# A change to a kernel

A Trainium2 kernel in raw Bass. Each change is traced through the code before it is run; then its result is given, and at the end why.

## The inputs

From the reference program:

~~~python
D_MODEL = 1024
BATCH = 1
SEQ = 256
DEPTH = 2
HEAD_DIM = 64
N_HEADS = D_MODEL // HEAD_DIM
D_FF = 4 * D_MODEL
DECAY_LORA = 64
AAA_LORA = 64
GATE_LORA = 160
N_SHIFT_MIX = 6
BLOCK_Q = 128
N_A_LAYERS = DEPTH // 2
N_B_LAYERS = DEPTH - N_A_LAYERS
NORM_EPS = 1e-6
GN_EPS = 64e-5
N_MIXERS = 2
NEG = -1e30
D_FF_2 = 4 * D_MODEL
RET_HEADS = 4
RET_DK = D_MODEL // RET_HEADS
RET_DV = 2 * RET_DK
RET_CHUNK = 128
RET_THETA = 10000.0
RET_IN = 2 * RET_HEADS * RET_DK + 2 * RET_HEADS * RET_DV
MOBA_HEADS = 8
MOBA_DH = D_MODEL // MOBA_HEADS
MOBA_BLOCK = 256
MOBA_TOPK = 3
MOBA_QCHUNK = 8
ROPE_THETA = 500000.0
ROPE_DIM = MOBA_DH // 4
MOBA_IN = 3 * MOBA_HEADS * MOBA_DH
_drawn_inputs = setup_inputs
def setup_inputs(seed=0):
    out = dict(first_inputs(seed))
    for name, value in second_inputs(seed + 1).items():
        if name != "x":
            out[name + "_2"] = value
    return out
def setup_inputs(seed=0):
    import zlib
    import numpy as np
    out = dict(_drawn_inputs(seed))
    spreads = {}
    factors = {'rwkv_w1': 8.0,
     'rwkv_w2': 8.0,
     'rwkv_a0': 2.977,
     'rwkv_a1': 3.052,
     'rwkv_a2': 3.171,
     'rwkv_k_k': 4.025,
     'rwkv_lnx_w': 2.787,
     'rwkv_lnx_b': 5.155,
     'kv_norm_g': 2.99,
     'k_norm_g': 5.84,
     'attn_norm_g': 5.918,
     'q_norm_g': 6.089,
     'ln_mlp_post_1_2': 2.787,
     'ln_mix_post_1_2': 2.904}
    for name, (base, spread) in spreads.items():
        noise = np.random.default_rng([zlib.crc32(name.encode()), seed]).standard_normal(out[name].shape)
        drawn = base * np.exp(spread * noise) if base else spread * noise
        out[name] = __import__('jax').numpy.asarray(drawn.astype(out[name].dtype))
    for name, factor in factors.items():
        out[name] = (out[name] * factor).astype(out[name].dtype)
    return out
~~~

## The kernel

This version passes the check below. Parts that the changes do not touch are left out, as marked.

~~~python
from contextlib import ExitStack
import numpy as np
import concourse.bass as bass
from concourse import mybir
F32 = mybir.dt.float32
F32R = mybir.dt.float32r
ACT = mybir.ActivationFunctionType
ALU = mybir.AluOpType
AXX = mybir.AxisListType.X
P = 128
D = 1024
T = 256
FF = 4096
MT = T // P
KT = D // P
RAW_RING, SPLIT_RING = 4, 2
UK, UN = 4, 512
NH = 16
HD = 64
# ... lines 20 to 25 left out
GEMMS = [("k", 8, 2), ("v", 8, 2), ("r", 8, 2), ("rwo", 8, 2), ("mlp0", 0, 0),
         ("fk", 8, 2), ("fq", 8, 2), ("fv", 8, 2), ("fo", 8, 2), ("mlp1", 0, 0),
         ("rq", 8, 2), ("rk", 8, 2), ("rv", 8, 4), ("rg", 8, 4), ("reo", 16, 2), ("mlp2", 0, 0),
         ("mq", 8, 2), ("mk", 8, 2), ("mv", 8, 2), ("mo", 8, 2), ("mlp3", 0, 0)]
READER = {"r": "act", "k": "act", "v": "act", "rwo": "sum", "fk": "act", "fv": "act", "fq": "act",
# ... lines 31 to 50 left out
U0, CHUNK0, READ_COUNT, UNITS = plan()
# ... lines 52 to 55 left out
TURNS = [("rwkv", "rwkv_norm_g", 8, True, 0), ("rwo", None, 8, False, 0), ("mlp0", "mlp_norm_g0", 8, True, 0),
         ("kv", "kv_norm_g", 8, True, 0), ("attn", "attn_norm_g", 8, False, 1), ("fo", None, 8, False, 0),
# ... lines 58 to 60 left out
TI = {t[0]: i for i, t in enumerate(TURNS)}
# ... lines 62 to 71 left out
TURNED0, SPLIT0, NORM0 = turn_counts()
RESIDUALS = {"rwkv": 0, "mlp0": 4, "kv": 8, "mlp1": 12, "ret": 16, "mlp2": 20, "moba": 24, "mlp3": 28}
ROOTS = {"rwkv": 0, "kv": 1, "ret": 2, "moba": 3}
FEEDS = ("rwo", "mlp0", "kv", "attn", "mlp1", "ret", "mlp2", "moba", "mlp3")
def turn_bank(name, b):
    return (6, 7, 4, 5)[b] if name in FEEDS else 4 + b % 4
def constants():
# ... lines 79 to 94 left out
    c["head_spread"] = (i[:, None] == (32 * (h // 2 % 4) + 2 * (h // 8) + h % 2)[None, :]).astype(f)
# ... lines 96 to 118 left out
def build(nc, a, out):
    with ExitStack() as ctx:
        def sb(name, shape, dt=F32):
            return ctx.enter_context(nc.sbuf_tensor(name, shape, dt))
        def sem(name):
            return ctx.enter_context(nc.semaphore(name))
        X = sb("X", [P, MT, D])
        raw = sb("raw", [P, RAW_RING, UK, UN])
        whi = sb("whi", [P, SPLIT_RING, UK, UN], F32R)
# ... lines 128 to 133 stand in the diff
        small = sb("small", [P, 128])
        att_nmax = sb("att_nmax", [P, 4, MT])
        att_sum = sb("att_sum", [P, NH, MT])
        ret_sums = sb("ret_sums", [P, RET_H * MT])
        NA = 24320
        arena = sb("arena", [P, NA])
        psum = [ctx.enter_context(nc.psum_tensor(f"bank{i}", [P, 512], F32)) for i in range(8)]
# ... lines 141 to 197 left out
        YQS = [raw[:, 2, 0], raw[:, 2, 0]] + [at(10496, UN)] * 2
        LNROW = raw[:, 3].rearrange("p (i k) n -> p i (k n)", i=2)
        ones, mids = at(24064, P), small[:, 104:120].unsqueeze(2)
        SPREAD = at(23040, KT, P)
        fK, fKP, fV, fQ = at(0, KT, T), at(8240, NH, T), at(12336, MT, D), at(14384, KT, T)
        fSQ, negc, frn = at(16432, KT, T), at(18480, T), at(18736, T)
# ... lines 204 to 210 stand in the diff
        rQ, rK = at(1536, RET_H, 2, T), at(7168, RET_H, 2, T)
        rV, rG = at(9216, MT, 2 * D), at(13312, MT, 2 * D)
        rA, rB = [at(17408 + 512 * i, 2, T) for i in range(2)], [at(18432 + 512 * i, 2, T) for i in range(2)]
        rPT = [at(o, 384) for o in (19456, 19840, 17408, 17792)]
        RET_BANK = [4, 6, 0, 2]
        POST = at(20224, 2, D)
# ... lines 217 to 229 left out
        lnrow_in, fox_in, ret_in, moba_in = sem("lnrow_in"), sem("fox_in"), sem("ret_in"), sem("moba_in")
        post_in, out_done = sem("post_in"), sem("out_done")
        ss_done, ms_done, sd_done, rstd_done, xn_ready = (sem(n) for n in (
            "ss_done", "ms_done", "sd_done", "rstd_done", "xn_ready"))
# ... lines 234 to 244 left out
        lw_ready, centred, exps_ready, sq_ready, sums_ready, sums_ms, sums_sd, rn_ready, rn_spread, spread_read = (
            sem(n) for n in ("lw_ready", "centred", "exps_ready", "sq_ready", "sums_ready", "sums_ms", "sums_sd",
                             "rn_ready", "rn_spread", "spread_read"))
# ... lines 248 to 264 left out
        wf_hi, wf_lo, f_prod, f_z, f_abs, f_ln, negc_ready, zeroed, bias_in = (sem(n) for n in (
            "wf_hi", "wf_lo", "f_prod", "f_z", "f_abs", "f_ln", "negc_ready", "zeroed", "bias_in"))
# ... lines 267 to 320 left out
        def _(act):
            done = [0]
            def hi_unit(u):
# ... lines 324 to 326 left out
                act.activation(whi[:, u % SPLIT_RING], raw[:, u % RAW_RING], ACT.Copy).then_inc(hi_done, 1)
            def hi_upto(n):
                while done[0] < min(n, UNITS):
                    hi_unit(done[0])
                    done[0] += 1
# ... lines 332 to 341 left out
            def root(name):
                act.wait_ge(ms_done, ROOTS[name] + 1)
                act.activation(norm_sd, norm_v, ACT.Sqrt).then_inc(sd_done, 1)
            def norm_first():
# ... lines 346 to 348 left out
                act.wait_ge(rstd_done, 1)
                for f in range(2):
                    s = slice(f * UN, (f + 1) * UN)
                    act.activation(XN[:, 1, s], X[:, 1, s], ACT.Copy, scale=norm_rstd[:, 1:2]).then_inc(xn_act, 1)
            def fetch(func):
                act.activation(small[:, 0:1], eps_col, func)
            def turn_hi(name, banks=None):
                i = TI[name]
                _, g, kt, _, half = TURNS[i]
                for b in banks or range(kt // 2):
                    act.wait_ge(turned, TURNED0[i] + b + 1)
                    if name == "attn":
                        act.wait_ge(turned_lo, SPLIT0[TI["kv"]] + b + 1)
# ... lines 362 to 384 left out
            def by_token(dst, func=ACT.Copy):
                return lambda n, j, b: act.activation(dst[:, j, n * UN:(n + 1) * UN], b[:, :], func,
                                                      scale=norm_rstd[:, j:j + 1])
            def mlp(i, after):
                b, name, t0 = U0[f"mlp{i}"], f"mlp{i}", 4 * MLP_STEPS * i
                def low_half(t):
# ... lines 391 to 396 left out
                    act.activation(UPL[:, t % 4], psum[up_bank(t)][:, T:2 * T], ACT.Copy).then_inc(up_low, 1)
                def hidden_hi(t):
                    act.wait_ge(square_done, t0 + t + 1)
                    act.activation(XH[:, KT + t % 8], HID[:, t % 4], ACT.Copy).then_inc(h_hi, 1)
# ... lines 401 to 422 left out
            def post_norm(i, u_of, bank0):
                for n in range(2):
# ... lines 425 to 427 left out
                    for m in range(MT):
# ... lines 429 to 436 left out
                        if n:
                            act.wait_ge(pms_done, 2 * i + m + 1)
                            act.activation(post_sd[:, m:m + 1], post_ms[:, m:m + 1], ACT.Sqrt, scale=1.0 / D,
                                           bias=norm_w[:, m:m + 1] if i % 2 else eps_col).then_inc(psd_done, 1)
            def head_squares(i, src):
                act.activation(KKSQ if i == 0 else fSQ, src, ACT.Square).then_inc(sq_ready, 1)
            def head_roots(i):
                act.wait_ge(sums_ms, i + 1)
                r = rn if i == 0 else frn
                act.activation(r, r, ACT.Sqrt).then_inc(sums_sd, 1)
            def attention(a0, heads, L, E, PT, name):
                for h in range(heads + 1):
                    if h < heads:
# ... lines 450 to 452 left out
                        for m in range(MT):
                            c0, c1 = (0, P) if m == 0 else (P, 3 * P)
                            ins = act.activation(E[:, h % 2, c0:c1], L[:, h % 2, c0:c1], ACT.Exp,
                                                 bias=att_nmax[:, h % 4, m:m + 1],
# ... lines 457 to 460 left out
                    if h >= 1:
# ... lines 462 to 465 left out
                        act.activation(PT[:, g % 2], psum[2 + g % 2][:, 0:384], ACT.Copy).then_inc(pt_ready, 1)
# ... lines 467 to 476 left out
            for b in range(4):
# ... lines 478 to 480 left out
                act.activation(XH[:, 2 * b:2 * b + 2], XM[0][:, 2 * b:2 * b + 2], ACT.Copy).then_inc(first_hi, 1)
            def mix_to_hi(order, half):
                act.wait_ge(mixed, order)
                act.activation(XH[:, half * KT:(half + 1) * KT], XM[order % 2], ACT.Copy).then_inc(mix_hi, 1)
# ... lines 485 to 503 left out
            for q, (dst, bias) in enumerate(((sT, "w0"), (aT, "a0"))):
                for b in range(4):
                    act.wait_ge(lora2, 4 * q + b + 1)
                    for j in range(2):
                        ins = act.activation(dst[:, 2 * b + j], bank_kt(4 + b)[:, j], ACT.Sigmoid,
                                             bias=gain(bias, 2 * b + j))
                    ins.then_inc(lora2_read, 1)
                if q == 0:
                    act.wait_ge(lora2_read, 4)
                    act.wait_ge(mix_lo, 2)
                    act.activation(lwT, sT, ACT.Copy, scale=-float(np.exp(-0.5))).then_inc(lw_ready, 1)
            head_roots(0)
            hi_upto(U0["r"] + 1)
            act.wait_ge(centred, 1)
            act.activation(E1, Lx, ACT.Exp).then_inc(exps_ready, 1)
            act.activation(E2, Lx, ACT.Exp, scale=-1.0).then_inc(exps_ready, 1)
            act.activation(state_scale, state_scale, ACT.Exp).then_inc(scale_ready, 1)
            read_chunk("v", 1, by_token_plain(V))
            hi_upto(U0["r"] + 3)
            act.wait_ge(spread_read, 4)
            for b in range(4):
                act.wait_ge(lora2, 8 + b + 1)
                act.activation(G[:, b // 2, (b % 2) * UN:(b % 2 + 1) * UN], psum[4 + b][:, :], ACT.Copy)\
# ... lines 527 to 529 left out
            hi_upto(U0["r"] + 4)
            def corner(c):
                for f in range(2):
                    act.wait_ge(first_masked, 2 * c + f + 1)
                    act.activation(MB[:, f], psum[4 + f][:, :].rearrange("p (h s) -> p h s", h=KT), ACT.Copy)\
                        .then_inc(beta_ready, 1)
                for f in range(2):
                    act.wait_ge(corner_prod, 2 * c + f + 1)
                    act.activation(X2[0:HD, f], psum[f][0:HD, :].rearrange("p (h s) -> p h s", h=KT), ACT.Copy)\
# ... lines 539 to 543 left out
            def norm_root(r):
                act.wait_ge(gn_ms, r + 1)
                act.activation(gn_var, gn_var, ACT.Sqrt).then_inc(gn_sd, 1)
# ... lines 547 to 549 left out
            for c in range(2):
# ... lines 551 to 554 left out
                for i in range(5):
                    for f in range(2):
                        act.wait_ge(half_prod, 10 * c + 2 * i + f + 1)
                        act.activation(PM[c][:, f], psum[4 + f][:, :].rearrange("p (h s) -> p h s", h=KT), ACT.Copy)\
# ... lines 559 to 561 left out
                    if c == 0 and i == 4:
                        hi_upto(U0["rwo"] + 2)
# ... lines 564 to 567 left out
                for f in range(2):
                    act.wait_ge(p1_prod, 2 * c + f + 1)
                    act.activation(X2[HD:P, f], psum[4 + f][HD:P, :].rearrange("p (h s) -> p h s", h=KT), ACT.Copy)\
                        .then_inc(p1_ready, 1)
                for f in range(2):
                    act.wait_ge(doubled, 10 * c + 8 + f + 1)
                    act.activation(PM[c][HD:P, f], TT_[HD:P, f], ACT.Copy).then_inc(t22_ready, 1)
                for f in range(2):
                    act.wait_ge(t12_prod, 2 * c + f + 1)
                    act.activation(PM[c][0:HD, f], psum[6 + f][0:HD, :].rearrange("p (h s) -> p h s", h=KT),
                                   ACT.Copy, scale=-1.0).then_inc(t12_ready, 1)
                if c == 0:
                    act.wait_ge(bonus_sum, 1)
                    act.activation(rn, psum[7][:, 0:T], ACT.Copy).then_inc(bonus_copied, 1)
                for g in range(4):
                    G_ = 4 * c + g
                    act.wait_ge(rhs_prod, G_ + 1)
                    act.activation(SR[g % 2], psum[4][:, 0:256], ACT.Copy, scale=-1.0).then_inc(rhs_ready, 1)
                    if c == 0 and g == 0:
                        act.wait_ge(bonus_turned, 1)
                        for q in range(2):
                            act.activation(
                                bonus[:, q * NH:(q + 1) * NH].rearrange("p (b j f) -> p j b f", b=2, j=4),
                                psum[7][:, T + q * P:T + (q + 1) * P].rearrange("p (j w) -> p j w", j=4)[:, :, 0:4]
                                .rearrange("p j (b f) -> p j b f", b=2), ACT.Copy).then_inc(bonus_read, 1)
                    if c == 0:
                        act.wait_ge(keys_turned, g + 1)
                        act.activation(KB, psum[6][:, :].rearrange("p (h s) -> p h s", h=4), ACT.Copy)\
# ... lines 596 to 599 left out
                    act.activation(SA[g % 2], psum[4][:, 256:512], ACT.Copy).then_inc(sa_ready, 1)
                    act.wait_ge(y_prod, G_ + 1)
                    act.activation(Y[:, c, g * 256:(g + 1) * 256], psum[5][:, 0:256], ACT.Copy).then_inc(y_ready, 1)
# ... lines 603 to 608 left out
            hi_upto(U0["rwo"] + 3)
            turn_hi("rwo", (2, 3))
            hi_upto(U0["rwo"] + 4 + 1)
            turn_hi("mlp0", (0, 1))
            hi_upto(U0["rwo"] + 4 + 2)
            turn_hi("mlp0", (2, 3))
            mlp(0, "kv")
            turn_hi("kv", (2, 3))
            hi_upto(U0["fk"] + 3)
            turn_hi("attn")
            read_chunk("fk", 0, by_feature(fK))
            hi_upto(U0["fk"] + 4)
            for q in range(4):
                square("kv", q)
            hi_upto(U0["fk"] + 5)
            fetch(ACT.Sqrt)
            root("kv")
            read_chunk("fk", 1, by_feature(fK))
# ... lines 627 to 651 stand in the diff
            hi_upto(U0["fo"] + 4 + 1)
            turn_hi("mlp1", (0, 1))
            hi_upto(U0["fo"] + 4 + 2)
            turn_hi("mlp1", (2, 3))
            fetch(ACT.Sqrt)
            mlp(1, "ret")
# ... lines 658 to 663 left out
            hi_upto(U0["rv"])
            act.wait_ge(rstd_done, NORM0[TI["ret"]] + 1)
# ... lines 666 to 669 left out
            def head_rms(h):
# ... lines 671 to 675 left out
                act.activation(ret_sums[:, 2 * h:2 * h + 2], ret_sums[:, 2 * h:2 * h + 2], ACT.Sqrt).then_inc(ret_sd, 1)
            fetch(ACT.Sqrt)
            hi_upto(U0["reo"] + 2)
# ... lines 679 to 683 left out
            hi_upto(U0["reo"] + 3)
# ... lines 685 to 687 left out
            hi_upto(U0["mlp2"] + 2)
            turn_hi("mlp2", (2, 3))
            mlp(2, None)
            act.wait_ge(rstd_done, NORM0[TI["mlp2"]] + 1)
            post_norm(1, lambda n: U0["mlp2"] + MLP_UNITS - 1 + n, 2)
            turn_hi("moba", (0, 1))
            hi_upto(U0["mq"] + 2)
# ... lines 695 to 697 left out
            hi_upto(U0["mq"] + 3)
            root("moba")
            hi_upto(U0["mv"] + 2)
            act.wait_ge(rstd_done, NORM0[TI["moba"]] + 1)
            read_chunk("mv", 0, by_token(mV))
            fetch(ACT.Exp)
            read_chunk("mv", 1, by_token(mV))
            attention(NH, MOBA_H, mL, mE, mPT, "mo")
# ... lines 706 to 708 left out
            hi_upto(U0["mlp3"] + 2)
            turn_hi("mlp3", (2, 3))
            mlp(3, None)
            act.wait_ge(rstd_done, NORM0[TI["mlp3"]] + 1)
            post_norm(3, lambda n: U0["mlp3"] + MLP_UNITS - 1 + n, 2)
        @block.vector
        def _(dve):
            done = [0]
            steps = [0]
            def step(ins):
                steps[0] += 1
                ins.then_inc(dve_step, 1)
                dve.wait_ge(dve_step, steps[0])
            def lo_unit(u):
                dve.wait_ge(hi_done, u + 1)
                dve.tensor_tensor(wlo[:, u % SPLIT_RING], raw[:, u % RAW_RING],
                                  whi[:, u % SPLIT_RING].bitcast(F32), ALU.subtract).then_inc(lo_done, 1)
            def lo_upto(n):
                while done[0] < min(n, UNITS):
                    lo_unit(done[0])
                    done[0] += 1
            def stats(name):
                n = NORM0[TI[name]]
                dve.wait_ge(ss_done, 4 * (n + 1))
                step(dve.tensor_tensor(norm_ms, norm_ss[:, :, 0], norm_ss[:, :, 1], ALU.add))
                last = dve.tensor_scalar(norm_v, norm_ms, 1.0 / D, NORM_EPS, ALU.mult, ALU.add)
# ... lines 735 to 737 left out
                else:
                    step(last)
# ... lines 740 to 743 left out
                else:
                    if name == "kv":
# ... lines 746 to 748 left out
                last.then_inc(rstd_done, 1)
                dve.wait_ge(rstd_done, n + 1)
# ... lines 751 to 755 left out
            def turn_lo(name, banks=None):
                i = TI[name]
                _, g, kt, _, half = TURNS[i]
                for b in banks or range(kt // 2):
# ... lines 760 to 762 left out
                    if g is None:
                        dve.tensor_tensor(XL[:, k:k + 2], src, XH[:, k:k + 2].bitcast(F32), ALU.subtract)\
                            .then_inc(turned_lo, 1)
                        continue
                    for j in range(2):
                        ins = dve.scalar_tensor_tensor(XL[:, k + j], src[:, j], gain(g, 2 * b + j),
                                                       XH[:, k + j].bitcast(F32), ALU.mult, ALU.subtract)
                    ins.then_inc(turned_lo, 1)
            def residual_chunks(name, after):
                for n in range(2):
# ... lines 773 to 778 left out
                    for m in range(MT):
                        x = X[:, m, n * UN:(n + 1) * UN]
                        dve.tensor_tensor(x, x, psum[(g % 2) * 2 + m][:, :], ALU.add).then_inc(residual, 1)
            def mlp(i, after):
# ... lines 783 to 810 left out
                if after:
                    for n in range(2):
# ... lines 813 to 816 left out
                        for m in range(MT):
                            x = X[:, m, n * UN:(n + 1) * UN]
                            dve.scalar_tensor_tensor(x, psum[2 + 2 * n + m][:, :], norm_w[:, m:m + 1], x,
                                                     ALU.mult, ALU.add).then_inc(residual, 1)
# ... lines 821 to 845 left out
            def head_means(i, scale, eps):
                r, bank = (rn, 0) if i == 0 else (frn, 4)
                dve.wait_ge(sums_ready, i + 1)
                dve.tensor_scalar(r, psum[bank][:, 0:T], scale, eps, ALU.mult, ALU.add).then_inc(sums_ms, 1)
# ... lines 850 to 855 left out
            def head_sums(i, scale, eps):
                head_means(i, scale, eps)
                head_inverses(i)
# ... lines 859 to 871 left out
            def attention(a0, heads, scale, L, CAUSAL, dh, O, name):
                per = 512 // (MT * dh)
                for h in range(heads + 4):
                    if h < heads:
# ... lines 876 to 878 left out
                        dve.scalar_tensor_tensor(L[:, h % 2], psum[h % 2][:, 0:384], scale, CAUSAL,
                                                 ALU.mult, ALU.add).then_inc(masked, 1)
# ... lines 881 to 905 left out
            def mix_to_lo(j, order, half):
                dve.wait_ge(mix_hi, j)
                s = slice(half * KT, (half + 1) * KT)
                dve.tensor_tensor(XL[:, s], XM[order % 2], XH[:, s].bitcast(F32), ALU.subtract).then_inc(mix_lo, 1)
            def first_to_lo(b):
                dve.wait_ge(first_hi, b + 1)
                s = slice(2 * b, 2 * b + 2)
                dve.tensor_tensor(XL[:, s], XM[0][:, s], XH[:, s].bitcast(F32), ALU.subtract).then_inc(first_lo, 1)
# ... lines 914 to 958 left out
            dve.tensor_tensor(Lx, Lx, mids.broadcast_to((P, 2 * KT, LW)), ALU.subtract).then_inc(centred, 1)
# ... lines 960 to 962 left out
            for b in range(4):
                dve.wait_ge(rn_spread, b + 1)
                dve.tensor_tensor(kkT[:, b:KT:4], KKR[:, b:KT:4], bank_kt(4 + b), ALU.mult).then_inc(spread_read, 1)
            lo_upto(10)
            dve.wait_ge(spread_read, 4)
# ... lines 968 to 978 left out
            dve.scalar_tensor_tensor(kT, sqT, 1.0, kT, ALU.add, ALU.mult).then_inc(prepared, 1)
# ... lines 980 to 988 left out
            def prepare(c):
# ... lines 990 to 992 left out
                for f in range(2):
                    dve.wait_ge(turn_prod, 2 * c + f + 1)
                    step(dve.tensor_tensor(TI_[:, f], bank8(6 + f), eight(0), ALU.mult))
                    dve.tensor_tensor(TI_[:, f], TI_[:, f], eight(1), ALU.add).then_inc(ti_ready, 1)
# ... lines 997 to 999 left out
            def level(c, i, work):
                for f in range(2):
# ... lines 1002 to 1004 left out
                    dve.tensor_tensor(TI_[rows, f], TI_[rows, f], bank8(6 + f)[rows], ALU.subtract).then_inc(inv_doubled, 1)
# ... lines 1006 to 1008 left out
                    else:
                        dve.wait_ge(step_prod, 2 * c + f + 1)
                        dve.tensor_tensor(TT_[:, f], TT_[:, f], bank8(f), ALU.subtract).then_inc(doubled, 1)
# ... lines 1012 to 1030 left out
            def group_norm(r, part):
                y2 = Y[:, r // 2, (r % 2) * UN:(r % 2 + 1) * UN]
                y = y2.rearrange("p (h d) -> p h d", h=8)
                if part == 0:
                    dve.wait_ge(y_ready, 2 * r + 2)
                    step(dve.tensor_reduce(gn_mean, y, AXX, ALU.add))
                    step(dve.tensor_scalar(gn_mean, gn_mean, 1.0 / HD, None, ALU.mult))
                elif part == 1:
                    dve.tensor_tensor(y, y, gn_mean.unsqueeze(2).broadcast_to((P, 8, HD)), ALU.subtract)\
                        .then_inc(y_centred, 1)
                elif part == 2:
                    dve.wait_ge(y_squared, r + 1)
                    step(dve.tensor_reduce(gn_var, YQS[r].rearrange("p (h d) -> p h d", h=8), AXX, ALU.add))
                    dve.tensor_scalar(gn_var, gn_var, 1.0 / HD, GN_EPS, ALU.mult, ALU.add).then_inc(gn_ms, 1)
                elif part == 3:
                    dve.wait_ge(gn_sd, r + 1)
                    step(dve.reciprocal(gn_var, gn_var))
                    step(dve.tensor_tensor(y, y, gn_var.unsqueeze(2).broadcast_to((P, 8, HD)), ALU.mult))
                elif part == 4:
                    dve.wait_ge(gate_ready, r + 1)
                    step(dve.tensor_tensor(y2, y2, G[:, r // 2, (r % 2) * UN:(r % 2 + 1) * UN], ALU.mult))
                else:
                    v = W[:, (r % 2) * UN:(r % 2 + 1) * UN] if r >= 2 else V[:, 0, r * UN:(r + 1) * UN]
                    dve.tensor_tensor(y2, y2, v, ALU.add)\
# ... lines 1055 to 1107 left out
            residual_chunks("rwo", "mlp0")
            lo_upto(U0["mlp0"] + 2)
            turn_lo("mlp0", (2, 3))
            mlp(0, "kv")
            lo_upto(U0["fk"] + 3)
            turn_lo("attn")
# ... lines 1114 to 1123 stand in the diff
                for j in range(2):
                    p = b + 4 * j
                    for f in range(2):
                        s = slice(f * HD, (f + 1) * HD)
# ... lines 1128 to 1144 stand in the diff
                    p = b + 4 * j
                    for f in (1, 0):
                        s = slice(f * HD, (f + 1) * HD)
# ... lines 1148 to 1158 stand in the diff
            lo_upto(U0["mlp1"] + 2)
            turn_lo("mlp1", (2, 3))
            mlp(1, "ret")
            stats("ret")
            lo_upto(U0["rq"] + 3)
            dve.wait_ge(ret_in, 16 * 3)
            dve.wait_ge(row_ready, 1)
            dve.tensor_tensor(rCOS, psum[6][:, 0:T], rCOS, ALU.mult)
            step(dve.tensor_tensor(rSIN, psum[6][:, 0:T], rSIN, ALU.mult))
            cos2 = rCOS.unsqueeze(1).broadcast_to((P, 2, T))
            sin2 = rSIN.unsqueeze(1).broadcast_to((P, 2, T))
            for i, (name, dst) in enumerate((("rq", rQ), ("rk", rK))):
                for n in range(2):
# ... lines 1172 to 1175 left out
                    for j in range(2):
# ... lines 1177 to 1182 left out
                        dve.tensor_tensor(dst[:, h, 0], rA[s][:, 0], rB[s][:, 1], ALU.subtract)
                        dve.tensor_tensor(dst[:, h, 1], rB[s][:, 0], rA[s][:, 1], ALU.add).then_inc(rotated, 1)
# ... lines 1185 to 1194 left out
            def head_norm(h):
                dve.wait_ge(ret_ss, 2 * h + 2)
                s = ret_sums[:, 2 * h:2 * h + 2]
                dve.tensor_scalar(s, s, 1.0 / RET_DV, NORM_EPS, ALU.mult, ALU.add).then_inc(ret_ms, 1)
                dve.wait_ge(ret_sd, h + 1)
                step(dve.reciprocal(s, s))
# ... lines 1201 to 1231 left out
            step(dve.tensor_copy(mRB, psum[6][:, 0:T]))
# ... lines 1233 to 1241 left out
            def rope(i, name, src, b):
# ... lines 1243 to 1246 left out
                step(dve.tensor_tensor(mTMP[0:ROPE], bank_kt(4 + b)[0:ROPE],
                                       mSIN[0:ROPE].unsqueeze(1).broadcast_to((ROPE, 2, T)), ALU.mult))
                step(dve.tensor_tensor(mTMP2[0:ROPE], x, mCOS[0:ROPE].unsqueeze(1).broadcast_to((ROPE, 2, T)),
                                       ALU.mult))
                dve.tensor_tensor(x, mTMP[0:ROPE], mTMP2[0:ROPE], ALU.add).then_inc(roped, 1)
# ... lines 1252 to 1262 left out
            attention(NH, MOBA_H, MOBA_D ** -0.5, mL, mCAUSAL, MOBA_D, mO, "mo")
# ... lines 1264 to 1270 left out
        def _(pool):
            pool.wait_ge(const_in, 16 * (len(CONST_KEEP) - 2))
            pool.wait_ge(sums_ready, 1)
            pool.dma_start(SPREAD0.rearrange("p k f -> p (k f)"), a["head_spread"]).then_inc(spread_in, 16)
# ... lines 1275 to 1286 left out
            def gate(r):
# ... lines 1288 to 1290 left out
                bs = bonus[:, c * NH + (r % 2) * 8:c * NH + (r % 2) * 8 + 8]
# ... lines 1292 to 1299 left out
                pool.tensor_tensor(w, w, LNROW[:, 1, cols], ALU.add).then_inc(pool_step, 1)
# ... lines 1301 to 1316 left out
            level_masks(1)
            for r in range(1, 4):
                gate(r)
            pool.wait_ge(h_lo, 4 * MLP_STEPS)
            pool.dma_start(wf.rearrange("p k n -> p (k n)"), a["wf"]).then_inc(fox_in, 16)
            pool.dma_start(fbias[0:NH, :], a["f_bias"]).then_inc(fox_in, 16)
# ... lines 1323 to 1335 stand in the diff
                pool.dma_start(dst, a[n]).then_inc(ret_in, 16)
            for i in range(2):
                pool.dma_start(POST[:, i], a[ROWS[2 + i]].partition_broadcast(P)).then_inc(post_in, 16)
            pool.wait_ge(h_lo, 12 * MLP_STEPS)
            for n, dst, k in (("rope_cos", mCOS, ROPE), ("rope_sin", mSIN, ROPE), ("rope_swap", mSWAP, P),
                              ("causal", mCAUSAL, P)):
# ... lines 1342 to 1346 left out
        def _(pe):
            def turn(name, src, banks=None):
                i = TI[name]
# ... lines 1350 to 1388 left out
            def chunk(name, n, form, half=0, kts=KT, ready=None, mid=None, by_rows=False):
                g = CHUNK0[name] + n
                if g >= 2 and READ_COUNT[g - 2][0] != "sum":
                    who, c = READ_COUNT[g - 2]
                    pe.wait_ge(acc_read[who], c)
                for kg in range(kts // UK):
                    u = U0[name] + n * (kts // UK) + kg
                    pe.wait_ge(lo_done, u + 1)
                    s = u % SPLIT_RING
                    for k in range(UK):
                        kt = kg * UK + k
                        if ready is not None and n == 0 and kt % 2 == 0:
                            ready(kt // 2)
                        if mid is not None and kt == mid[0]:
                            mid[1]()
                        if by_rows and kg == kts // UK - 1:
                            break
                        first, last = kt == 0, kt == kts - 1
                        x = half * KT + kt
                        if form == "token":
                            for m in range(MT):
                                ins = passes(psum[(g % 2) * 2 + m][:, :], (XH, XL), (whi, wlo),
                                             (slice(None), x, slice(m * P, (m + 1) * P)),
                                             (slice(None), s, k), first, last)
                        else:
                            for f in range(UK):
                                o = psum[(g % 2) * 2 + f // 2][:, (f % 2) * T:(f % 2 + 1) * T]
                                ins = passes(o, (whi, wlo), (XH, XL),
                                             (slice(None), s, k, slice(f * P, (f + 1) * P)),
                                             (slice(None), x), first and f % 2 == 0, last and f % 2 == 1)
                    if by_rows and kg == kts // UK - 1:
                        for m in range(MT):
                            for k in range(UK):
                                x = half * KT + kg * UK + k
                                ins = passes(psum[(g % 2) * 2 + m][:, :], (XH, XL), (whi, wlo),
                                             (slice(None), x, slice(m * P, (m + 1) * P)),
                                             (slice(None), s, k), False, k == UK - 1)
                            if m == 0:
                                ins.then_inc(half_done, 1)
                    ins.then_inc(unit_used, 1)
            def split_ready(name, fed=True):
                def ready(b):
                    if b == 1 and not fed:
                        feed(name, 1)
                    pe.wait_ge(turned_lo, SPLIT0[TI[name]] + b + 1)
                return ready
            def mlp(i, after):
                b, name, t0 = U0[f"mlp{i}"], f"mlp{i}", 4 * MLP_STEPS * i
                def up(u, j, kg):
                    pe.wait_ge(lo_done, u + 1)
                    for f in range(UK):
# ... lines 1440 to 1445 left out
                        for k2 in range(0, UK, 2):
                            kt = kg * UK + k2
                            if t == 0:
                                pe.wait_ge(turned_lo, SPLIT0[TI[name]] + kt // 2 + 1)
                            cols = slice(f * P, (f + 1) * P)
                            for e in range(2):
                                pe.matmul(bank[:, :], whi[:, u % SPLIT_RING, k2 + e, cols],
                                          XHL[:, kt + e].rearrange("p h t -> p (h t)"), start=(kt + e == 0), stop=False)
# ... lines 1454 to 1484 left out
            def head_sums(i, sq):
                pe.wait_ge(sq_ready, i + 1)
                for p in range(KT):
                    q, j = p // 4, p % 4
                    ins = pe.matmul(psum[4 if i else 0][32 * j:32 * j + 32, 0:T], keep["head_window"][:, 14 - 2 * q:46 - 2 * q],
                                    sq[:, p], start=(q == 0), stop=(q == 1 and i == 0))
                if i:
                    pe.wait_ge(rstd_done, NORM0[TI["kv"]] + 1)
                    for m in range(MT):
                        ins = pe.matmul(psum[4][:, m * P:(m + 1) * P], norm_w[:, m:m + 1].broadcast_to((P, P)),
                                        ident[:, :], start=False, stop=(m == 1))
                ins.then_inc(sums_ready, 1)
            def head_spread(i, r):
                pe.wait_ge(rn_ready, i + 1)
                pe.wait_ge(spread_in, 16 if i == 0 else 32)
                for p in range(KT):
                    q, j = p // 4, p % 4
                    rows = slice(32 * j, 32 * j + 32)
                    ins = pe.matmul(psum[4 + j][:, q * T:(q + 1) * T], (SPREAD if i else SPREAD0)[rows, p], r[rows],
                                    start=(q == 0), stop=(q == 1))
                    if q:
                        ins.then_inc(rn_spread, 1)
# ... lines 1507 to 1546 left out
            def att_ready(a0, name, O):
                def ready(b):
# ... lines 1549 to 1551 left out
                    pe.wait_ge(turned_lo, SPLIT0[TI[name]] + b + 1)
# ... lines 1553 to 1569 left out
            chunk("k", 0, "feature", 0, ready=lambda b: pe.wait_ge(first_lo, b + 1))
# ... lines 1571 to 1574 left out
            chunk("v", 0, "token", 1, ready=lambda b: pe.wait_ge(mix_lo, 1))
# ... lines 1576 to 1597 left out
            def gates():
                pe.wait_ge(spread_read, 4)
# ... lines 1600 to 1607 left out
            chunk("r", 0, "feature", 0, ready=lambda b: pe.wait_ge(mix_lo, 2), mid=(4, gates))
# ... lines 1609 to 1824 left out
                            feed("mlp0", 0)
                        for m in range(MT):
                            ins = passes(psum[(g % 2) * 2 + m][:, :], (XH, XL), (whi, wlo),
                                         (slice(None), kt, slice(m * P, (m + 1) * P)), (slice(None), u % SPLIT_RING, k),
                                         kt == 0, kt == KT - 1)
                    ins.then_inc(unit_used, 1)
            mlp(0, "kv")
# ... lines 1832 to 1851 stand in the diff
            pe.wait_ge(bias_in, 16 * 4)
            attention(0, NH, HD, lambda h: fQ2[h % 2][:, h // 2], lambda h: fKP[:, h], fE, fPT, fV, "fo", fO)
            chunk("fo", 0, "token", ready=att_ready(0, "fo", fO))
            chunk("fo", 1, "token", mid=(6, lambda: feed("mlp1", 0)))
            mlp(1, "ret")
            def ret_row():
                pe.wait_ge(rstd_done, NORM0[TI["ret"]] + 1)
                spread_row(norm_rstd, 6, 0, P).then_inc(row_ready, 1)
            chunk("rq", 0, "feature", ready=split_ready("ret", False), mid=(6, ret_row))
            chunk("rq", 1, "feature")
            for n in range(2):
                chunk("rk", n, "feature")
            for n in range(4):
                chunk("rv", n, "token")
            for n in range(3):
                chunk("rg", n, "token")
# ... lines 1868 to 1887 left out
            chunk("rg", 3, "token")
# ... lines 1889 to 1892 left out
            def reo_ready(b):
# ... lines 1894 to 1896 left out
                pe.wait_ge(turned_lo, SPLIT0[TI["reo"]] + b + 1)
            chunk("reo", 0, "token", kts=2 * KT, ready=reo_ready)
            chunk("reo", 1, "token", kts=2 * KT, by_rows=True)
# ... lines 1900 to 1912 left out
            chunk("mq", 0, "feature", ready=split_ready("moba"))
            def moba_row():
                pe.wait_ge(rstd_done, NORM0[TI["moba"]] + 1)
                spread_row(norm_rstd, 6, 0, P).then_inc(row_ready, 1)
            chunk("mq", 1, "feature", mid=(2, moba_row))
            chunk("mk", 0, "feature")
            rope_swap(0, "mq", mQ)
            chunk("mk", 1, "feature")
            chunk("mv", 0, "token")
            rope_swap(1, "mk", mK)
            chunk("mv", 1, "token")
            pe.wait_ge(acc_read["act"], READ_COUNT[CHUNK0["mv"]][1])
            pe.wait_ge(roped, 8)
            attention(NH, MOBA_H, MOBA_D, lambda h: mQ[:, h], lambda h: mK[:, h], mE, mPT, mV, "mo", mO)
            chunk("mo", 0, "token", ready=att_ready(NH, "mo", mO))
            chunk("mo", 1, "token", by_rows=True)
# ... lines 1929 to 1942 left out
def laid_out(i):
# ... lines 1944 to 1959 left out
    o["wf"] = by_partition(np.concatenate([f["kv_w"][:, 2 * D::2], f["kv_w"][:, 2 * D + 1::2]], 1))
    o["f_bias"] = np.concatenate([f["kv_f_bias"].reshape(-1)[::2], f["kv_f_bias"].reshape(-1)[1::2]]).reshape(NH, 1)
    cols = np.arange(D).reshape(RET_H, P, 2).transpose(0, 2, 1).reshape(-1)
    ret, mo = f["w_in_0_2"], f["w_in_1_2"]
    w = {"r": f["rwkv_w_rkv"][0, 0], "k": f["rwkv_w_rkv"][0, 1], "v": f["rwkv_w_rkv"][0, 2],
         "rwo": f["rwkv_w_o"][0], "fk": f["kv_w"][:, :D], "fv": f["kv_w"][:, D:2 * D],
         "fq": f["attn_w_q"][0], "fo": f["attn_w_o"][0],
# ... lines 1967 to 1985 left out
~~~

## The check

Each version is built for the chip and then run in the instruction-level simulator with its race detector on. The run must end, and the outputs must be finite and agree with the reference within bounds. A version can fail by a data race, a semaphore race, a deadlock, NaN or inf, wrong values, a read of memory that it has not written, or a refusal by the build. The simulator fills memory that was never written with NaN and refuses most reads of bytes that still belong to an earlier tile.

## Change 1, to the kernel above

~~~diff
--- before.py
+++ after.py
@@ -128,6 +128,7 @@
         wlo = sb("wlo", [P, SPLIT_RING, UK, UN], F32R)
         XHL = sb("XHL", [P, 2 * KT, 2, T], F32R)
         XH, XL = XHL[:, :, 0], XHL[:, :, 1]
+        WFH, WFL = (sb(n, [P, KT * NH], F32R)[:, :] for n in ("wf_high", "wf_low"))
         vecs = sb("vecs", [P, len(VECS), KT])
         keep = {n: sb(f"c_{n}", list(a[n].shape)) for n in CONST_KEEP if n != "causal"}
         ident = keep["ident"]
@@ -204,7 +205,6 @@
         fQ2 = [fQ, fSQ]
         wf, fz, fl = at(18992, KT, NH), at(19120, T), at(19376, T)
         fc, fbias = at(19632, T), at(7600, 1)
-        WFH, WFL = (XHL[:, KT, i, 0:KT * NH] for i in range(2))
         fL, fE, fPT = at(19888, 2, 384), at(20656, 2, 384), at(21424, 2, 384)
         fO, fCAUSAL = at(22192, MT, D), at(7200, 384)
         rDEC, rCOS, rSIN = at(0, RET_H, T), at(1024, T), at(1280, T)
@@ -627,25 +627,27 @@
             hi_upto(U0["fq"] + 2)
             act.wait_ge(acc_read["act"], READ_COUNT[CHUNK0["fk"] + 1][1])
             head_squares(1, fK)
+            act.wait_ge(fox_in, 16 * 3)
+            act.activation(WFH, wf.rearrange("p k n -> p (k n)"), ACT.Copy).then_inc(wf_hi, 1)
             read_chunk("fq", 0, by_feature(fQ))
             hi_upto(U0["fq"] + 4)
             head_roots(1)
+            act.wait_ge(f_abs, 1)
+            act.activation(fl[0:NH, :], fl[0:NH, :], ACT.Exp, scale=-1.0).then_inc(f_abs, 1)
+            act.wait_ge(f_abs, 2)
+            act.activation(fl[0:NH, :], fl[0:NH, :], ACT.Ln, bias=1.0).then_inc(f_ln, 1)
+            fetch(ACT.Sqrt)
             read_chunk("fq", 1, by_feature(fQ))
             act.wait_ge(acc_read["act"], READ_COUNT[CHUNK0["fq"] + 1][1])
             hi_upto(U0["fv"] + 2)
             act.wait_ge(sums_ready, 2)
             head_squares(2, fQ)
-            act.wait_ge(fox_in, 16 * 3)
-            act.activation(WFH, wf.rearrange("p k n -> p (k n)"), ACT.Copy).then_inc(wf_hi, 1)
+            hi_upto(U0["fv"] + 3)
+            head_roots(2)
+            fetch(ACT.Exp)
             act.wait_ge(rstd_done, NORM0[TI["kv"]] + 1)
             read_chunk("fv", 0, by_token(fV))
             hi_upto(U0["fv"] + 4)
-            head_roots(2)
-            act.wait_ge(f_abs, 1)
-            act.activation(fl[0:NH, :], fl[0:NH, :], ACT.Exp, scale=-1.0).then_inc(f_abs, 1)
-            act.wait_ge(f_abs, 2)
-            act.activation(fl[0:NH, :], fl[0:NH, :], ACT.Ln, bias=1.0).then_inc(f_ln, 1)
-            fetch(ACT.Exp)
             read_chunk("fv", 1, by_token(fV))
             attention(0, NH, fL, fE, fPT, "fo")
             turn_hi("fo")
@@ -1114,10 +1116,24 @@
             lo_upto(U0["fk"] + 5)
             stats("kv")
             lo_upto(U0["fq"] + 4)
+            dve.wait_ge(wf_hi, 1)
+            dve.tensor_tensor(WFL, wf.rearrange("p k n -> p (k n)"), WFH.bitcast(F32), ALU.subtract).then_inc(wf_lo, 1)
+            dve.wait_ge(f_prod, 1)
+            dve.wait_ge(fox_in, 16 * 3)
+            step(dve.tensor_copy(fc[0:NH, :], psum[5][0:NH, T:2 * T]))
+            step(dve.tensor_tensor(fz[0:NH, :], psum[5][0:NH, 0:T], fc[0:NH, :], ALU.add))
+            step(dve.tensor_tensor(fz[0:NH, :], psum[6][0:NH, 0:T], fz[0:NH, :], ALU.mult))
+            dve.tensor_scalar(fz[0:NH, :], fz[0:NH, :], fbias[0:NH, :], None, ALU.add).then_inc(f_z, 1)
+            dve.wait_ge(f_z, 1)
+            dve.scalar_tensor_tensor(fl[0:NH, :], fz[0:NH, :], -1.0, fz[0:NH, :], ALU.mult, ALU.max)\
+                .then_inc(f_abs, 1)
             head_sums(1, 1.0 / HD, 0.0)
             lo_upto(U0["fv"] + 2)
-            dve.wait_ge(wf_hi, 1)
-            dve.tensor_tensor(WFL, wf.rearrange("p k n -> p (k n)"), WFH.bitcast(F32), ALU.subtract).then_inc(wf_lo, 1)
+            dve.wait_ge(f_ln, 1)
+            step(dve.scalar_tensor_tensor(fz[0:NH, :], fz[0:NH, :], 0.0, fl[0:NH, :], ALU.min, ALU.subtract))
+            step(dve.memset(fl, 1.0))
+            step(dve.tensor_tensor_scan(fc[0:NH, :], fl[0:NH, :], fz[0:NH, :], 0.0, ALU.mult, ALU.add))
+            dve.tensor_scalar(negc[0:NH, :], fc[0:NH, :], -8.0, None, ALU.mult).then_inc(negc_ready, 1)
             dve.wait_ge(zeroed, 1)
             for b in range(4):
                 dve.wait_ge(rn_spread, 4 + b + 1)
@@ -1128,17 +1144,8 @@
                         ins = dve.scalar_tensor_tensor(fKP[s, 2 * p + f], bank_kt(4 + b)[s, j],
                                                        gain("k_norm_g", p)[s], fK[s, p], ALU.mult, ALU.mult)
                 ins.then_inc(spread_read, 1)
-            lo_upto(U0["fv"] + 4)
             head_sums(2, 1.0 / HD, 0.0)
-            dve.wait_ge(f_prod, 1)
-            dve.wait_ge(fox_in, 16 * 3)
-            step(dve.tensor_copy(fc[0:NH, :], psum[5][0:NH, T:2 * T]))
-            step(dve.tensor_tensor(fz[0:NH, :], psum[5][0:NH, 0:T], fc[0:NH, :], ALU.add))
-            step(dve.tensor_tensor(fz[0:NH, :], psum[6][0:NH, 0:T], fz[0:NH, :], ALU.mult))
-            dve.tensor_scalar(fz[0:NH, :], fz[0:NH, :], fbias[0:NH, :], None, ALU.add).then_inc(f_z, 1)
-            dve.wait_ge(f_z, 1)
-            dve.scalar_tensor_tensor(fl[0:NH, :], fz[0:NH, :], -1.0, fz[0:NH, :], ALU.mult, ALU.max)\
-                .then_inc(f_abs, 1)
+            lo_upto(U0["fv"] + 3)
             for b in range(4):
                 dve.wait_ge(rn_spread, 8 + b + 1)
                 for j in range(2):
@@ -1148,11 +1155,8 @@
                         ins = dve.scalar_tensor_tensor(fQ2[f][s, p], bank_kt(4 + b)[s, j],
                                                        gain("q_norm_g", p)[s], fQ[s, p], ALU.mult, ALU.mult)
                 ins.then_inc(spread_read, 1)
-            dve.wait_ge(f_ln, 1)
-            step(dve.scalar_tensor_tensor(fz[0:NH, :], fz[0:NH, :], 0.0, fl[0:NH, :], ALU.min, ALU.subtract))
-            step(dve.memset(fl, 1.0))
-            step(dve.tensor_tensor_scan(fc[0:NH, :], fl[0:NH, :], fz[0:NH, :], 0.0, ALU.mult, ALU.add))
-            dve.tensor_scalar(negc[0:NH, :], fc[0:NH, :], -8.0, None, ALU.mult).then_inc(negc_ready, 1)
+                if b == 0:
+                    lo_upto(U0["fv"] + 4)
             lo_upto(U0["fo"] + 1)
             attention(0, NH, 1.0 / 8, fL, fCAUSAL, HD, fO, "fo")
             residual_chunks("fo", "mlp1")
@@ -1323,13 +1327,13 @@
             pool.dma_start(fCAUSAL, a["causal"]).then_inc(fox_in, 16)
             pool.dma_start(SPREAD.rearrange("p k f -> p (k f)"), a["head_spread"]).then_inc(spread_in, 16)
             pool.memset(fKP, 0.0).then_inc(zeroed, 1)
+            pool.wait_ge(negc_ready, 1)
+            for f in range(2):
+                pool.dma_start(fKP[HD * (1 - f):HD * (1 - f) + 1, f:NH:2, :], negc[8 * f:8 * f + 8, :])\
+                    .then_inc(bias_in, 16)
             pool.wait_ge(spread_read, 12)
             for f in range(2):
                 pool.dma_start(fQ2[f][HD * (1 - f):HD * (1 - f) + 1].rearrange("p k t -> p (k t)"), a["ones_row"])\
-                    .then_inc(bias_in, 16)
-            pool.wait_ge(negc_ready, 1)
-            for f in range(2):
-                pool.dma_start(fKP[HD * (1 - f):HD * (1 - f) + 1, f:NH:2, :], negc[8 * f:8 * f + 8, :])\
                     .then_inc(bias_in, 16)
             pool.wait_ge(h_lo, 8 * MLP_STEPS)
             for n, dst in (("ret_decay", at(0, RET_H * T)), ("ret_cos", rCOS), ("ret_sin", rSIN)):
@@ -1832,20 +1836,23 @@
             chunk("fk", 0, "feature", ready=split_ready("kv", False))
             chunk("fk", 1, "feature")
             chunk("fq", 0, "feature", 1, ready=lambda b: pe.wait_ge(turned_lo, SPLIT0[TI["fo"]]))
-            head_sums(1, fSQ)
-            chunk("fq", 1, "feature", 1)
-            head_spread(1, frn)
-            chunk("fv", 0, "token")
-            pe.wait_ge(spread_read, 8)
-            head_sums(2, fSQ)
             pe.wait_ge(fox_in, 16 * 3)
             pe.wait_ge(wf_lo, 1)
             for k in range(KT):
                 cols = slice(k * NH, (k + 1) * NH)
                 pe.matmul(psum[5][0:NH, :], WFH[:, cols], XHL[:, k].rearrange("p h t -> p (h t)"), start=(k == 0), stop=False)
                 pe.matmul(psum[5][0:NH, 0:T], WFL[:, cols], XH[:, k], start=False, stop=(k == KT - 1))
+            pe.wait_ge(rstd_done, NORM0[TI["kv"]] + 1)
             spread_row(norm_rstd, 6, 0, NH).then_inc(f_prod, 1)
+            head_sums(1, fSQ)
+            chunk("fq", 1, "feature", 1)
             pe.wait_ge(f_z, 1)
+            head_spread(1, frn)
+            def query_sums():
+                pe.wait_ge(spread_read, 5)
+                head_sums(2, fSQ)
+            chunk("fv", 0, "token", mid=(4, query_sums))
+            pe.wait_ge(spread_read, 8)
             head_spread(2, frn)
             chunk("fv", 1, "token")
             pe.wait_ge(spread_read, 12)
~~~

### Trace

1. Hunks in order.
 - Allocations: `WFH`, `WFL` become own F32R buffers of KT*NH = 128 columns, 512 bytes each per partition. The aliases in `XHL[:, KT]` go.
 - ACT: `wf_hi` copy, `Exp`/`Ln` on `fl`, and `head_roots(2)` move earlier.
 - DVE: `wf_lo`, the gate block (banks 5, 6; `f_z`, `f_abs`) and the scan (`negc_ready`) move earlier. `lo_upto(fv+4)` is split.
 - Pool: the two `fKP` bias DMAs move ahead of `wait_ge(spread_read, 12)`.
 - PE: gate matmuls go between fq0 and `head_sums(1)`. `head_sums(2)` becomes the `mid` of fv0.

2. Space. The growth is 1024 bytes. `vecs` and `keep` have sizes in omitted lines, so the total cannot be formed. The operands stay F32R, as before, and `WFL` has its `.bitcast(F32)` partner.

3. Who writes `wf` before the early copy? ACT has `act.wait_ge(fox_in, 16 * 3)` directly before it. The three DMAs (wf, f_bias, causal) sum to 48, so 48 means all landed. DVE's `WFL` waits `wf_hi` 1, which carries that order. PE waits `wf_lo` 1. Closed by those lines.

4. Are banks 5 and 6 free for the earlier gate matmuls? kv and attn turns use banks 6, 7, 4, 5. fq0's ready waits `turned_lo` at `SPLIT0["fo"]`, which counts every attn low turn, and each of those subtracts its high copy. `norm_rstd` feeds bank 6 and now has `pe.wait_ge(rstd_done, NORM0["kv"] + 1)`. The moving operand `XHL[:, k]`, k = 0..7, is the kv half, still intact because fv reads it later.

5. Does `head_spread(1)` overwrite banks 5 and 6 under DVE's reads? The last PSUM read is the stepped `psum[6]` multiply, before `f_z`; PE waits `f_z` 1 first. Bank 4 holds the sums: DVE reads it in `head_means(1)`, which precedes `rn_ready` 2. Both close.

6. `query_sums` in fv0 at kt = 4 writes bank 4, while the chunk accumulates in banks 0 and 1. `spread_read` 5 is 4 from the first spread plus b = 0, whose bank is 4. Banks 5 to 7 may still be read, but are untouched. `head_spread(2)` follows `spread_read` 8 and `rn_ready` 3. `fSQ` is rewritten by ACT after `sums_ready` 2, and by DVE only after `rn_spread` 9, past PE's read.

7. Deadlock, first trips. PE runs fq0 on units fq, fq+1. ACT reads fq0 and raises fq+2, fq+3 (`hi_upto(fq+4)`). DVE passes `lo_upto(fq+4)`, then does `wf_lo`. PE issues `f_prod` and `head_sums(1)`. DVE does the gate and `head_means(1)`, and ACT's `head_roots(1)` is met. `f_abs` goes 1 (DVE), 2 (ACT), then `f_ln`.

8. Middle and last trips. `hi_upto(fv+3)` raises unit fv+2 into the slot of fv. fv's `unit_used` fires after kg = 0, before the mid at kt = 4, so PE does not wait on itself. ACT then meets `sums_ms` 3 from DVE. DVE does `lo_upto(fv+3)`, then the b = 0 multiply needing `rn_spread` 9, available after fv0. `lo_upto(fv+4)` needs ACT past its fv0 read, which needs only PE's fv0. fv1 then has both units. No cycle is visible.

9. In-place `fl`, `fz`, `fc`: ACT waits `f_abs` 1, then its own 2. DVE waits `f_ln` before reading. Each chained DVE write is a `step` or is followed by `dve.wait_ge(f_z, 1)`. `negc` is written once, then signals.

10. Pool, removed waits. Formerly the `fKP` DMAs came after `spread_read` 12 and `negc_ready`. DVE incremented both after its `dve.wait_ge(zeroed, 1)`, so either one proved that the memset had finished. Now the order is:
 `pool.memset(fKP, 0.0).then_inc(zeroed, 1)`
 `pool.wait_ge(negc_ready, 1)`
 `pool.dma_start(fKP[HD * (1 - f):..., f:NH:2, :], negc[...])`
 On DVE, `.then_inc(negc_ready, 1)` now stands before `dve.wait_ge(zeroed, 1)`.

11. Does another link carry `zeroed` back to Pool? The `negc_ready` chain includes `f_ln` from ACT, `f_abs`, `f_prod` from PE, `wf_lo`, `fox_in`, `rstd_done`, `spread_in`. `fox_in` and `spread_in` are DMAs issued before the memset. None follows its completion. The DVE wait on `zeroed` comes one line too late.

12. Does Pool program order suffice? The Trainium skill, on the GPSIMD engine, states that completion gates whatever waits on the instruction's semaphore and does not hold back the next Pool instruction: each Q7 core goes on to the next instruction as soon as its own share is done. Row 64 belongs to core 4, while descriptors are made by cores 0 and 1 and the bytes are moved by the DMA engines. So the memset of row 64 and the DMA into row 64 are two writes to the same bytes with no completion wait between them. If the zero landed last, the bias would be lost. In time the memset has a long lead, so values would most likely be right, but no wait or drain orders the pair. The kernel itself waits on completion in same-engine chains (`step`, `dve.wait_ge(f_z, 1)`).

13. Remaining: these DMAs now overlap DVE's `fKP[s, 2p+f]` writes. For f = 0 the DMA has row 64 of even heads and DVE rows 0 to 63; for f = 1, row 0 of odd heads against rows 64 to 127. Disjoint. `bias_in` still totals 64, which PE awaits in full. The ones rows keep `spread_read` 12.

14. Weighing: slots, banks and waits elsewhere close. The one fault is the `fKP` memset against the bias DMA, whose order vanished when `negc_ready` moved ahead of the `zeroed` wait. The race detector should report it whatever the timing; the doubt is whether it counts Pool's issue order as ordering. The forecast is a data race.

Verdict before the run: it fails with a data race (chance of passing: 24 in 100).

### Result

The version failed with a data race.

~~~text
RaceCondition: Single-core race (core 0)
WRITE(arena) without proper synchronization with prior op WRITE(arena) which is Pool instruction #48, but this WRITE is only synchronized with Pool instructions through #43. The current op is SDMA packets on SWDGE queue 0 (qPoolDynamic) engines 0,1,2,3,4,5,6,7,8,9,10,11,12,13,14,15 (#7 on engine 0).
Prior Instruction I-5077 :  PL Memset out=[dt.float32@arena_set+8240:[[24320, 128], [1, 4096]]] mode=Const constant=0  update:S[zeroed]++1
Current Instruction I-5079 :  PL DMACopy wait:S[negc_ready]>=1 out=[dt.float32@arena_set+1564720:[[24320, 1], [512, 8], [1, 256]]] in=[dt.float32@arena_set+18480:[[24320, 8], [1, 1], [1, 256]]] queue=qPoolDynamic mode=Copy oob_is_err=True cce_op=AluOpType.bypass single_packet=False ant_dge_precooked=False  update:S[bias_in]+=16
~~~

## Trying a fix

Steps 10 to 12 found this. I-5077, Pool instruction #48, is the `fKP` memset; I-5079 is the bias DMA on SWDGE queue 0, ordered only through Pool #43. The repair supplies Pool's own wait on `zeroed`; no printed place shows the same slip.

~~~diff
--- before.py
+++ after.py
@@ -1328,4 +1328,5 @@
             pool.dma_start(SPREAD.rearrange("p k f -> p (k f)"), a["head_spread"]).then_inc(spread_in, 16)
             pool.memset(fKP, 0.0).then_inc(zeroed, 1)
+            pool.wait_ge(zeroed, 1)
             pool.wait_ge(negc_ready, 1)
             for f in range(2):
~~~

The new wait holds both `fKP` bias DMAs until the memset has completed, and leaves the early DVE scan and DMAs where the change put them. It cannot deadlock: the memset stands before it in Pool order and needs nothing after it. No count or space total changes. The remaining risk is a second fault that the first one hid, in the moved bank or ring waits; those closed when traced again, so passing is likely. Chance of passing: 88 in 100.

The patched version passed the check.

The pass confirms that Pool's wait on `zeroed` orders the memset before both bias DMAs, and that no second fault shows in the simulator; the patched version was not run on a chip. The patch cures the fault and gives up only the chance to issue these DMAs before the memset completes. Moving DVE's `dve.wait_ge(zeroed, 1)` above the `negc_ready` increment would be another place; no run tested it.

## Why change 1 failed

The rule is the one that step 12 takes from the Trainium skill's GPSIMD page: completion gates whatever waits on the instruction's semaphore and does not hold back the next Pool instruction. Before the change, `spread_read` 12 and `negc_ready` protected these DMAs, since DVE raised both after its wait on `zeroed`.

A memset write landing after the DMA would erase the bias row. The memset has a long lead, so wrong values are unlikely.

The trace in hindsight. Steps 10 to 12 decided it: they list the waits that went with the move and follow `negc_ready` back without meeting `zeroed`.

In step 12, "Row 64 belongs to core 4" holds for an operand that starts at partition 0, as `fKP` does here (the message shows 128 partitions), so it stands.

Recounted: 128 columns and 512 bytes per buffer, `fox_in` 48, `spread_read` 5 as 4 plus 1, `rn_spread` 9 and `bias_in` 64 all agree. Step 11 is loose in listing `spread_in`: its second increment is first awaited in `head_spread(1)`, which PE reaches after `f_z` and which no printed wait ahead of `negc_ready` follows. That link is an extra and changes nothing.

The result settles step 14's doubt: the detector does not take Pool's issue order as ordering a DMA after an earlier Pool memset. The patched version's pass supports steps 2 to 9 and 13 in the simulator. The total that step 2 could not form and parts of steps 4 to 8, such as the waits in `hi_unit` and the place of the `rn_ready` increment, rest on left-out lines.

To carry over. When a DMA moves ahead of a wait, or the increment it awaits moves earlier on another engine, check that the remaining waits or drains still imply completion of every earlier conflicting compute access to those bytes, one issued from the same queue, such as this memset, included.
